# Attention scores rebuilt as half-array row-tiled products over a shared head layout, with the dilated-attention steps rescheduled

A Trainium2 kernel in Tile, reviewed for correctness before it was run.

## The reference

~~~python
import jax, jax.numpy as jnp
from jax import lax
import numpy as np
D_MODEL = 1024
BATCH = 1
SEQ = 256
DEPTH = 1
HEAD_DIM = 64
MOBA_HEADS = 8
MOBA_BLOCK = 256
MOBA_TOPK = 3
MOBA_QCHUNK = 128
MOBA_W = MOBA_HEADS * HEAD_DIM
DIL_GROUPS = ((128, 1), (512, 4), (2048, 16))
DIL_HEADS_PER_GROUP = 4
DIL_HEADS = DIL_HEADS_PER_GROUP * len(DIL_GROUPS)
DIL_W = DIL_HEADS * HEAD_DIM
DIL_OUT_W = DIL_HEADS_PER_GROUP * HEAD_DIM
CONV_WIDTH = 512
CONV_K = 3
N_BRANCH = 3
SPLIT_SIZES = (MOBA_W, MOBA_W, MOBA_W, DIL_W, DIL_W, DIL_W,
               CONV_WIDTH, CONV_WIDTH, CONV_WIDTH, N_BRANCH * D_MODEL)
IN_COLS = sum(SPLIT_SIZES)
D_FF = 2816
FFN_CONV_K = 3
DN_ALPHA = (2 * DEPTH) ** 0.25
DN_BETA = (8 * DEPTH) ** -0.25
LN_EPS = 1e-5
kernel_name = "hybrid_moba_dilated_shortconv_deepnorm"
def layer_norm(x, g, b):
    xf = x.astype(jnp.float32)
    mu = jnp.mean(xf, axis=-1, keepdims=True)
    var = jnp.mean(jnp.square(xf - mu), axis=-1, keepdims=True)
    return ((xf - mu) * lax.rsqrt(var + LN_EPS)).astype(x.dtype) * g + b
def causal_dwconv(u, w):
    k = w.shape[0]
    s = u.shape[1]
    up = jnp.pad(u, ((0, 0), (k - 1, 0), (0, 0)))
    y = up[:, k - 1:k - 1 + s] * w[0]
    for j in range(1, k):
        y = y + up[:, k - 1 - j:k - 1 - j + s] * w[j]
    return y
def moba_attention(q, k, v):
    b, s, h, dh = q.shape
    nb = -(-s // MOBA_BLOCK)
    sp = nb * MOBA_BLOCK
    pad = ((0, 0), (0, sp - s), (0, 0), (0, 0))
    q, k, v = (jnp.pad(t, pad).transpose(0, 2, 1, 3) for t in (q, k, v))
    kb = k.reshape(b, h, nb, MOBA_BLOCK, dh)
    vb = v.reshape(b, h, nb, MOBA_BLOCK, dh)
    scale = HEAD_DIM ** -0.5
    kmean = jnp.mean(kb, axis=3)
    gate = jnp.einsum('bhsd,bhnd->bhsn', q, kmean).astype(jnp.float32)
    q_blk = jnp.arange(sp) // MOBA_BLOCK
    past = jnp.arange(nb)[None, :] < q_blk[:, None]
    gate = jnp.where(past, gate, -jnp.inf)
    n_sel = max(1, min(MOBA_TOPK, nb - 1))
    _, sel = lax.top_k(gate, n_sel)
    sel_valid = sel < q_blk[:, None]
    nc = sp // MOBA_QCHUNK
    qc_len = MOBA_QCHUNK
    def to_chunks(t):
        t = t.reshape(b, h, nc, qc_len, *t.shape[3:])
        return jnp.moveaxis(t, 2, 0)
    bi = jnp.arange(b)[:, None, None, None]
    hi = jnp.arange(h)[None, :, None, None]
    n_g = n_sel * MOBA_BLOCK
    def chunk_attn(args):
        qc, selc, validc, c = args
        q_pos = c * qc_len + jnp.arange(qc_len)
        blk = (c * qc_len) // MOBA_BLOCK
        kg = kb[bi, hi, selc]
        vg = vb[bi, hi, selc]
        ko = lax.dynamic_index_in_dim(kb, blk, axis=2, keepdims=False)
        vo = lax.dynamic_index_in_dim(vb, blk, axis=2, keepdims=False)
        s_sel = jnp.einsum('bhqd,bhqknd->bhqkn', qc, kg).astype(jnp.float32) * scale
        s_sel = jnp.where(validc[..., None], s_sel, -jnp.inf).reshape(b, h, qc_len, n_g)
        s_own = jnp.einsum('bhqd,bhnd->bhqn', qc, ko).astype(jnp.float32) * scale
        k_pos = blk * MOBA_BLOCK + jnp.arange(MOBA_BLOCK)
        s_own = jnp.where(k_pos[None, :] <= q_pos[:, None], s_own, -jnp.inf)
        p = jax.nn.softmax(jnp.concatenate([s_sel, s_own], axis=-1), axis=-1).astype(v.dtype)
        p_sel = p[..., :n_g].reshape(b, h, qc_len, n_sel, MOBA_BLOCK)
        return (jnp.einsum('bhqkn,bhqknd->bhqd', p_sel, vg)
                + jnp.einsum('bhqn,bhnd->bhqd', p[..., n_g:], vo))
    out = lax.map(chunk_attn, (to_chunks(q), to_chunks(sel), to_chunks(sel_valid),
                               jnp.arange(nc)))
    out = jnp.moveaxis(out, 0, 2).reshape(b, h, sp, dh)[:, :, :s]
    return out.transpose(0, 2, 1, 3).reshape(b, s, h * dh)
def dilated_group_attention(q, k, v, window, dilation):
    b, s, h, dh = q.shape
    span = window // dilation
    blk = span
    l = s // dilation
    nb = -(-l // blk)
    lp = nb * blk
    scale = HEAD_DIM ** -0.5
    def split(t):
        t = t.reshape(b, l, dilation, h, dh).transpose(0, 2, 3, 1, 4)
        return jnp.pad(t, ((0, 0), (0, 0), (0, 0), (0, lp - l), (0, 0)))
    def band(t):
        tb = t.reshape(b, dilation, h, nb, blk, dh)
        prev = jnp.pad(tb, ((0, 0), (0, 0), (0, 0), (1, 0), (0, 0), (0, 0)))[:, :, :, :-1]
        return jnp.concatenate([prev, tb], axis=4)
    qs, ks, vs = split(q), split(k), split(v)
    qb = qs.reshape(b, dilation, h, nb, blk, dh)
    kb, vb = band(ks), band(vs)
    sc = jnp.einsum('brhnqd,brhnkd->brhnqk', qb, kb).astype(jnp.float32) * scale
    q_pos = jnp.arange(nb)[:, None, None] * blk + jnp.arange(blk)[None, :, None]
    k_pos = jnp.arange(nb)[:, None, None] * blk - blk + jnp.arange(2 * blk)[None, None, :]
    dist = q_pos - k_pos
    mask = (dist >= 0) & (dist <= span) & (k_pos >= 0)
    sc = jnp.where(mask, sc, -jnp.inf)
    lse = jax.nn.logsumexp(sc, axis=-1)
    p = jnp.exp(sc - lse[..., None]).astype(v.dtype)
    o = jnp.einsum('brhnqk,brhnkd->brhnqd', p, vb)
    def merge(t):
        t = t.reshape(b, dilation, h, lp, *t.shape[5:])[:, :, :, :l]
        t = jnp.moveaxis(t, 3, 1)
        return t.reshape(b, s, h, *t.shape[4:])
    return merge(o), merge(lse)
def dilated_mixture(q, k, v):
    b, s = q.shape[:2]
    outs, lses = [], []
    for g, (window, dilation) in enumerate(DIL_GROUPS):
        hs = slice(g * DIL_HEADS_PER_GROUP, (g + 1) * DIL_HEADS_PER_GROUP)
        o, lse = dilated_group_attention(q[:, :, hs], k[:, :, hs], v[:, :, hs], window, dilation)
        outs.append(o)
        lses.append(lse)
    wts = jax.nn.softmax(jnp.stack(lses, axis=0), axis=0).astype(q.dtype)
    out = jnp.einsum('gbsh,gbshd->bshd', wts, jnp.stack(outs, axis=0))
    return out.reshape(b, s, DIL_OUT_W)
def mixer_sublayer(x, w_in, w_short_conv, w_moba_proj, w_dil_proj, w_conv_proj, w_mix_out):
    b, s, _ = x.shape
    split_points = tuple(int(i) for i in np.cumsum(SPLIT_SIZES)[:-1])
    qa, ka, va, qd, kd, vd, b_gate, c_gate, hc, gate_logits = jnp.split(
        x @ w_in, split_points, axis=-1)
    heads = lambda t, n: t.reshape(b, s, n, HEAD_DIM)
    y_moba = moba_attention(heads(qa, MOBA_HEADS), heads(ka, MOBA_HEADS), heads(va, MOBA_HEADS))
    y_conv = b_gate * causal_dwconv(c_gate * hc, w_short_conv)
    y_dil = dilated_mixture(heads(qd, DIL_HEADS), heads(kd, DIL_HEADS), heads(vd, DIL_HEADS))
    gates = jax.nn.sigmoid(gate_logits).reshape(b, s, N_BRANCH, D_MODEL)
    merged = (gates[:, :, 0] * (y_moba @ w_moba_proj)
              + gates[:, :, 1] * (y_conv @ w_conv_proj)
              + gates[:, :, 2] * (y_dil @ w_dil_proj))
    return merged @ w_mix_out
def conv_ffn_sublayer(x, w_up, w_ffn_conv, b_ffn_conv, w_down):
    u = causal_dwconv(x @ w_up, w_ffn_conv) + b_ffn_conv
    gate, val = jnp.split(u, 2, axis=-1)
    return (jax.nn.silu(gate) * val) @ w_down
def setup_inputs(seed: int = 0) -> dict:
    key = jax.random.key(seed)
    ks = jax.random.split(key, 16)
    nrm = lambda k, shape, sc: jax.random.normal(k, shape, jnp.float32) * sc
    L = DEPTH
    return {
        "x": nrm(ks[0], (BATCH, SEQ, D_MODEL), 1.0),
        "w_in": nrm(ks[1], (L, D_MODEL, IN_COLS), D_MODEL ** -0.5),
        "w_short_conv": nrm(ks[2], (L, CONV_K, CONV_WIDTH), CONV_K ** -0.5),
        "w_moba_proj": nrm(ks[3], (L, MOBA_W, D_MODEL), MOBA_W ** -0.5),
        "w_dil_proj": nrm(ks[4], (L, DIL_OUT_W, D_MODEL), DIL_OUT_W ** -0.5),
        "w_conv_proj": nrm(ks[5], (L, CONV_WIDTH, D_MODEL), CONV_WIDTH ** -0.5),
        "w_mix_out": nrm(ks[6], (L, D_MODEL, D_MODEL), DN_BETA * D_MODEL ** -0.5),
        "ln1_g": 1.0 + nrm(ks[7], (L, D_MODEL), 0.02),
        "ln1_b": nrm(ks[8], (L, D_MODEL), 0.02),
        "w_up": nrm(ks[9], (L, D_MODEL, 2 * D_FF), D_MODEL ** -0.5),
        "w_ffn_conv": nrm(ks[10], (L, FFN_CONV_K, 2 * D_FF), FFN_CONV_K ** -0.5),
        "b_ffn_conv": nrm(ks[11], (L, 2 * D_FF), 0.02),
        "w_down": nrm(ks[12], (L, D_FF, D_MODEL), DN_BETA * D_FF ** -0.5),
        "ln2_g": 1.0 + nrm(ks[13], (L, D_MODEL), 0.02),
        "ln2_b": nrm(ks[14], (L, D_MODEL), 0.02),
    }
def reference(x, w_in, w_short_conv, w_moba_proj, w_dil_proj, w_conv_proj, w_mix_out,
              ln1_g, ln1_b, w_up, w_ffn_conv, b_ffn_conv, w_down, ln2_g, ln2_b):
    for l in range(DEPTH):
        mix = mixer_sublayer(x, w_in[l], w_short_conv[l], w_moba_proj[l], w_dil_proj[l],
                             w_conv_proj[l], w_mix_out[l])
        x = layer_norm(DN_ALPHA * x + mix, ln1_g[l], ln1_b[l])
        ffn = conv_ffn_sublayer(x, w_up[l], w_ffn_conv[l], b_ffn_conv[l], w_down[l])
        x = layer_norm(DN_ALPHA * x + ffn, ln2_g[l], ln2_b[l])
    return x
_drawn_inputs = setup_inputs
def setup_inputs(seed=0):
    import zlib
    import numpy as np
    out = dict(_drawn_inputs(seed))
    spreads = {}
    factors = {'ln1_g': 2.75, 'ln1_b': 2.862, 'b_ffn_conv': 7.015, 'ln2_g': 2.738, 'ln2_b': 2.873}
    for name, (base, spread) in spreads.items():
        noise = np.random.default_rng([zlib.crc32(name.encode()), seed]).standard_normal(out[name].shape)
        drawn = base * np.exp(spread * noise) if base else spread * noise
        out[name] = __import__('jax').numpy.asarray(drawn.astype(out[name].dtype))
    for name, factor in factors.items():
        out[name] = (out[name] * factor).astype(out[name].dtype)
    return out
~~~

## The kernel before

This version passed the check below.

~~~python
from contextlib import ExitStack
import concourse.bass as bass
import concourse.tile as tile
from concourse import mybir
from concourse._compat import with_exitstack
F32 = mybir.dt.float32
F32R = mybir.dt.float32r
I32 = mybir.dt.int32
BF16 = mybir.dt.bfloat16
AF = mybir.ActivationFunctionType
OP = mybir.AluOpType
P = 128
T = 256
D = 1024
KT = D // P
DFF = 2816
NJ = DFF // P
ALPHA = 2.0 ** 0.25
EPS = 1e-5
NEG = -(2.0 ** 100)
BIG = 3.0e38
MOBA_Q, MOBA_K, MOBA_V = 0, 512, 1024
DIL_Q, DIL_K, DIL_V = 1536, 2304, 3072
CONV_B, CONV_C, CONV_H = 3840, 4352, 4864
GATE = 5376
RAW = 3
B2 = 61
WARM = 7
@with_exitstack
def trunk(ctx: ExitStack, tc, x, w_in, w_short_conv, w_moba_proj, w_dil_proj, w_conv_proj, w_mix_out,
          ln1_g, ln1_b, w_up, w_ffn_conv, b_ffn_conv, w_down, ln2_g, ln2_b, out):
    nc = tc.nc
    x = x[0]
    out = out[0]
    (w_in, w_short_conv, w_moba_proj, w_dil_proj, w_conv_proj, w_mix_out, w_up, w_ffn_conv,
     w_down) = (w[0] for w in (w_in, w_short_conv, w_moba_proj, w_dil_proj, w_conv_proj, w_mix_out,
                               w_up, w_ffn_conv, w_down))
    const = ctx.enter_context(tc.tile_pool(name="const", bufs=1))
    act = ctx.enter_context(tc.tile_pool(name="act", bufs=1))
    ps = ctx.enter_context(tc.tile_pool(name="ps", bufs=1, space=bass.MemoryType.PSUM))
    serial = [0]
    def fresh(name):
        serial[0] += 1
        return f"{name}{serial[0]}"
    def buf(dt=F32, shape=(P, 512)):
        return act.tile(list(shape), dt, tag="b2", name=fresh("b"), bufs=B2)
    def acc(shape=(P, 512)):
        return ps.tile(list(shape), F32, tag="acc", name=fresh("acc"), bufs=3)
    def att(shape=(P, 512)):
        return ps.tile(list(shape), F32, tag="att", name=fresh("att"), bufs=5)
    blocks = []
    def block(*parts):
        blocks.append(parts)
    def kview(w, c0, c1, k0=0, k1=None):
        k1 = w.shape[0] // P if k1 is None else k1
        return w[k0 * P:k1 * P, c0:c1].rearrange("(k p) c -> p k c", p=P)
    def columns(base, n):
        for b in range(n):
            c = base + 256 * b
            block(kview(w_in, c, c + 256))
    def wide(base):
        for k in (0, 4):
            block(kview(w_in, base, base + 512, k, k + 4))
    for k in (0, 4):
        block(kview(w_in, DIL_Q, DIL_Q + 512, k, k + 4))
    columns(DIL_Q + 512, 1)
    columns(DIL_K, 3)
    wide(DIL_V)
    columns(DIL_V + 512, 1)
    wide(MOBA_V)
    for b in range(2):
        columns(CONV_C + 256 * b, 1)
        columns(CONV_H + 256 * b, 1)
        columns(MOBA_Q + 256 * b, 1)
        columns(MOBA_K + 256 * b, 1)
    columns(CONV_B, 2)
    for c in range(0, D, 512):
        for g in range(3):
            wide(GATE + g * D + c)
        block(kview(w_dil_proj, c, c + 512), kview(w_conv_proj, c, c + 512, 0, 2))
        block(kview(w_conv_proj, c, c + 512, 2, 4), kview(w_moba_proj, c, c + 512, 0, 2))
        block(kview(w_moba_proj, c, c + 512, 2, 4))
    for b in range(4):
        block(kview(w_mix_out, 0, D, 2 * b, 2 * b + 2))
    for j in range(0, NJ + 2, 2):
        if j < NJ:
            block(kview(w_up, j * P, j * P + 256))
            block(kview(w_up, DFF + j * P, DFF + j * P + 256))
        for i in {2: (), 4: (0, 2)}.get(j, (j - 2,) if j else ()):
            block(kview(w_down, 0, D, i, i + 2))
    loads, pieces, ready, loading = [], [], [], [None]
    used, lead = [0], [10]
    def load_next(between=None):
        i = len(loads)
        if i >= len(blocks):
            return
        r = act.tile([P, 2048], F32, tag="raw", name=fresh("raw"), bufs=RAW)
        at = 0
        for p in blocks[i]:
            k, c = p.shape[1:]
            step = 1 if i < 2 else 2 if i == 2 else k
            for k0 in range(0, k, step):
                if between:
                    between(i * 4 + k0)
                n = step * c
                loading[0] = nc.sync.dma_start(r[:, at:at + n].rearrange("p (k c) -> p k c", c=c), p[:, k0:k0 + step, :])
                at += n
        loads.append(r)
        pieces.extend((r, c, c + 512 == at) for c in range(0, at, 512))
    def prep(n=1):
        for _ in range(n):
            i = len(ready)
            if i >= min(len(pieces), used[0] + lead[0]):
                return
            r, c, last = pieces[i]
            h, l = buf(F32R), buf(F32R)
            split(r[:, c:c + 512], h, l)
            ready.append((h, l))
            if last:
                load_next()
    def take(n):
        i = used[0]
        assert len(ready) >= i + n, (len(ready), i, n)
        return ready[i:i + n]
    def behind(last, f, *args):
        if last is None:
            return f(*args)
        with tc.issue_after(last.ins):
            return f(*args)
    in_order = [None]
    def split(src, h, l):
        if in_order:
            in_order[0] = behind(in_order[0], nc.scalar.copy, h, src)
        else:
            nc.scalar.copy(h, src)
        nc.vector.tensor_sub(l, src, h.bitcast(F32))
    side, late = [], []
    def tick(n, consume=None, ahead=1):
        used[0] += n
        while late:
            late.pop(0)()
        prep(n + ahead)
        if consume:
            consume()
        if side:
            side.pop(0)()
    warm = const.tile([P, 512], BF16, name="warm")
    nc.vector.memset(warm, 0.0)
    wps = acc()
    def warmed(n, c):
        for i in range(n):
            last = nc.tensor.matmul(wps[:, :c], warm[:, :P], warm[:, :c], start=True, stop=True)
        return last
    warmed(WARM, 512)
    xs = act.tile([P, 2, D], F32, tag="xs", name="xs", bufs=2)
    xv = x.rearrange("(t p) c -> p t c", p=P)
    def load_x(k):
        if k % 2 == 0:
            c = slice(k * P, (k + 2) * P)
            nc.sync.dma_start(xs[:, :, c], xv[:, :, c])
    for i in range(RAW):
        load_next(load_x if i < 2 else None)
    ident = const.tile([P, P], F32, name="ident")
    diff = const.tile([P, P], I32, name="diff")
    nc.gpsimd.iota(diff, pattern=[[-1, P]], base=0, channel_multiplier=1)
    nc.vector.tensor_scalar(ident, diff, 0.0, None, op0=OP.is_equal)
    xT = act.tile([P, KT, 2, T], F32R, tag="xT", name="xT")
    xTh, xTl = xT[:, :, 0, :], xT[:, :, 1, :]
    def transpose_x(k, k1):
        p = att((P, k1 - k, T))
        for a in range(k1 - k):
            for t in range(2):
                i = nc.tensor.transpose(p[:, a, t * P:(t + 1) * P], xs[:, t, (k + a) * P:(k + a + 1) * P], ident)
        split(p, xTh[:, k:k1, :], xTl[:, k:k1, :])
        return i
    def mm3(o, ah, al, bh, bl, first, last):
        nc.tensor.matmul(o, ah, bh, start=first, stop=False)
        nc.tensor.matmul(o, ah, bl, start=False, stop=False)
        nc.tensor.matmul(o, al, bh, start=False, stop=last)
    def cut(w, k, c0, c1):
        c = (k % 2) * 256
        return [t[:, c + c0:c + c1] for t in w[k // 2]]
    def project(consume, xh=xTh, xl=xTl, ahead=1):
        w = take(4)
        for c in range(2):
            o = acc((P, T))
            for k in range(KT):
                mm3(o, *cut(w, k, c * P, c * P + P), xh[:, k, :], xl[:, k, :], k == 0, k == KT - 1)
            tick(2, lambda: consume(c, o), ahead)
    def project_wide(consume, xT):
        w = take(4)
        for c in range(2):
            o = acc((P, 2, T))
            f = o.rearrange("p a t -> p (a t)")
            for k in range(KT):
                wh, wl = cut(w, k, c * P, c * P + P)
                nc.tensor.matmul(f, wh, xT[:, k, :, :].rearrange("p a t -> p (a t)"), start=k == 0, stop=False)
                nc.tensor.matmul(o[:, 1, :], wl, xT[:, k, 0, :], start=False, stop=k == KT - 1)
            tick(2, lambda: consume(c, o))
    def summed(o):
        s = buf(F32, (P, T))
        nc.scalar.copy(s, o[:, 1, :])
        nc.vector.tensor_add(s, o[:, 0, :], s)
        return s
    def by_tokens(xs, n, consume, ahead=1):
        o = [acc() for _ in range(2)]
        for k in range(0, n, 2):
            w = take(2)
            for i in range(2):
                xh, xl = xs(k + i)
                for t in range(2):
                    s = slice(t * P, (t + 1) * P)
                    mm3(o[t], xh[:, s], xl[:, s], *w[i], k + i == 0, k + i == n - 1)
            tick(2, (lambda: [consume(t, o[t]) for t in range(2)]) if k == n - 2 else None, ahead)
    def of_x(k):
        return xTh[:, k, :], xTl[:, k, :]
    def project_tokens():
        vs = [(buf(F32R, (P, 2, 256)), buf(F32R, (P, 2, 256))) for _ in range(2)]
        def consume(t, o):
            for i, (vh, vl) in enumerate(vs):
                split(o[:, 256 * i:256 * i + 256], vh[:, t, :], vl[:, t, :])
        by_tokens(of_x, KT, consume)
        return vs
    def project_tokens_half():
        w = take(4)
        vh, vl = buf(F32R, (P, 2, 256)), buf(F32R, (P, 2, 256))
        for t in range(2):
            s = slice(t * P, (t + 1) * P)
            o = acc((P, T))
            for k in range(KT):
                mm3(o, xTh[:, k, s], xTl[:, k, s], *cut(w, k, 0, 256), k == 0, k == KT - 1)
            tick(2, lambda: split(o, vh[:, t, :], vl[:, t, :]))
        return vh, vl
    HALF = (slice(0, 64), slice(64, 128))
    def queries(store):
        def consume(c, o):
            q = buf(F32R, (P, 2, T))
            for a in range(2):
                s = HALF[a]
                nc.scalar.copy(q[s, a, :], o[s, :])
            for a in range(2):
                s, n = HALF[a], HALF[1 - a]
                nc.vector.tensor_sub(q[n, a, :], o[s, :], q.bitcast(F32)[s, a, :])
            store.append(q)
        return consume
    def keys(store):
        def consume(c, o):
            k, kl = buf(F32R, (P, 2, T)), buf(F32R, (P, 2, T))
            for a in range(2):
                nc.gpsimd.memset(kl.bitcast(F32)[HALF[1 - a], a, :], 0.0)
            for a in range(2):
                s, n = HALF[a], HALF[1 - a]
                nc.scalar.copy(k[s, a, :], o[s, :])
                if a:
                    nc.scalar.copy(k[n, a, :], o[s, :])
            for a in range(2):
                s, n = HALF[a], HALF[1 - a]
                if not a:
                    nc.vector.tensor_copy(k[n, a, :], o[s, :])
                nc.vector.tensor_sub(kl[s, a, :], o[s, :], k.bitcast(F32)[s, a, :])
            store.append((k, kl))
        return consume
    def scores(o, q, k, a, t):
        qt = q[:, a, t * P:(t + 1) * P]
        for i in range(2):
            nc.tensor.matmul(o, qt, k[i][:, a, :], start=i == 0, stop=i == 1)
    def exponentials(e, parts):
        n = len(parts)
        st = act.tile([P, 5], F32, tag="st", name=fresh("st"), bufs=16)
        for i, (o, s, m) in enumerate(parts):
            nc.vector.tensor_tensor_reduce(o, s, m, -0.125, BIG if i == 0 else st[:, i - 1:i], OP.add, OP.min,
                                           st[:, i:i + 1])
        nc.scalar.activation(e, e, AF.Exp, bias=st[:, n - 1:n], scale=-1.0, accum_out=st[:, 3:4])
        return e, st
    def normalized(e, st):
        nc.vector.reciprocal(st[:, 4:5], st[:, 3:4])
        nc.vector.tensor_scalar(e, e, st[:, 4:5], None, op0=OP.mult)
    def turned(blks):
        n = len(blks)
        p = att((P, 4, P))
        for i, b in enumerate(blks):
            nc.tensor.transpose(p[:, i, :], b, ident)
        h, l = buf(F32R, (P, 4, P)), buf(F32R, (P, 4, P))
        split(p[:, :n, :], h[:, :n, :], l[:, :n, :])
        return h, l
    def etiles():
        return (act.tile([P, 768], F32, tag="e1", name=fresh("e1"), bufs=3),
                act.tile([P, 384], F32, tag="e0", name=fresh("e0"), bufs=3))
    def values(vs, ps, c):
        o = att((P, 2, T))
        cs = slice(c * P, (c + 1) * P)
        n = len(vs)
        for g, ((vh, vl), (p0, p1)) in enumerate(zip(vs, ps)):
            p0h, p0l = (t.rearrange("p a c -> p (a c)") for t in p0)
            mm3(o.rearrange("p a c -> p (a c)"), vh[:, 0, cs], vl[:, 0, cs], p0h, p0l, g == 0, False)
            mm3(o[:, :, P:], vh[:, 1, cs], vl[:, 1, cs], p1[0], p1[1], False, g == n - 1)
        return o
    def outputs(o, y):
        for a in range(2):
            s = HALF[a]
            split(o[s, a, :], y[0][s, :], y[1][s, :])
    def dilated(c, dq, dk, dv, y):
        es, ps, en = {}, {}, []
        def score(a):
            x, y, z = (att((P, 2, T)) for _ in range(3))
            q, k = [dq[g][c] for g in range(3)], [dk[g][c] for g in range(3)]
            for i, (o, g, t) in enumerate(((x[:, 0, :], 0, 1), (x[:, 1, :], 1, 1), (y[:, 0, :], 2, 1),
                                           (y[:, 1, :], 0, 0), (z[:, 0, :], 1, 0), (z[:, 1, :], 2, 0))):
                scores(o, q[g], k[g], a, t)
            e1, e0 = es[a] = etiles()
            f = "p g t c -> p (g t c)"
            en.append(exponentials(e1, [(e1[:, 0:512], x.rearrange("p a b -> p (a b)"), mask1[:, 0:2].rearrange(f)),
                                        (e1[:, 512:768], y[:, 0, :], mask1[:, 2:3].rearrange(f))]))
            en.append(exponentials(e0, [(e0[:, 0:P], y[:, 1, 0:P], mask1[:, 0, 1, :]),
                                        (e0[:, P:].rearrange("p (g c) -> p g c", g=2), z[:, :, 0:P],
                                         mask1[:, 1:3, 1, :])]))
        def normal():
            while en:
                normalized(*en.pop(0))
        def second():
            normal()
            score(1)
        def turn0():
            e1 = {(a, i): es[a][0][:, i * P:(i + 1) * P] for a in range(2) for i in range(6)}
            e0 = {(a, i): es[a][1][:, i * P:(i + 1) * P] for a in range(2) for i in range(3)}
            for g in range(3):
                ps[g] = [turned([e0[0, g], e1[0, 2 * g], e0[1, g], e1[1, 2 * g]]), None]
        def turn1():
            e1 = {(a, i): es[a][0][:, i * P:(i + 1) * P] for a in range(2) for i in range(6)}
            h, l = turned([e1[0, 1], e1[1, 1], e1[0, 3], e1[1, 3]])
            for g in range(2):
                ps[g][1] = h[:, 2 * g:2 * g + 2, :], l[:, 2 * g:2 * g + 2, :]
            h, l = turned([e1[0, 5], e1[1, 5]])
            ps[2][1] = h[:, 0:2, :], l[:, 0:2, :]
        def value():
            ps["o"] = values(dv, [ps[g] for g in range(3)], c)
        return [lambda: score(0), second, normal, turn0, turn1, value, lambda: outputs(ps["o"], y)]
    def moba(c, q, k, v, y):
        es, en, ps = [], [], []
        def score():
            e1, e0 = etiles()
            es.extend((e1, e0))
            for a in range(2):
                o = att((P, 2, T))
                for t in range(2):
                    scores(o[:, t, :], q[c], k[c], a, t)
                e = e1[:, a * T:a * T + T], e0[:, a * P:a * P + P]
                en.append(exponentials(e[0], [(e[0], o[:, 1, :], maskm.rearrange("p a c -> p (a c)"))]))
                en.append(exponentials(e[1], [(e[1], o[:, 0, 0:P], maskm[:, 1, :])]))
        def normal():
            while en:
                normalized(*en.pop(0))
        def turn():
            e1, e0 = es
            p0 = turned([e0[:, 0:P], e1[:, 0:P], e0[:, P:2 * P], e1[:, 2 * P:3 * P]])
            h, l = turned([e1[:, P:2 * P], e1[:, 3 * P:4 * P]])
            ps.append((p0, (h[:, 0:2, :], l[:, 0:2, :])))
        def value():
            ps.append(values([v], ps, c))
        return [score, normal, turn, value, lambda: outputs(ps[1], y)]
    def both(*fs):
        return lambda: [f() for f in fs]
    mask1 = const.tile([P, 3, 2, P], F32, name="mask1")
    maskm = const.tile([P, 2, P], F32, name="maskm")
    causal = maskm[:, 1, :]
    nc.vector.memset(maskm[:, 0, :], 0.0)
    nc.vector.tensor_scalar(causal, diff, 0.0, NEG, op0=OP.is_lt, op1=OP.mult)
    nc.vector.tensor_scalar(mask1[:, 0, 0, :], diff, 0.0, NEG, op0=OP.is_gt, op1=OP.mult)
    nc.vector.tensor_copy(mask1[:, 0, 1, :], causal)
    rem = buf(I32, (P, P))
    for g, m in ((1, 3), (2, 15)):
        nc.vector.tensor_single_scalar(rem, diff, m, op=OP.bitwise_and)
        nc.vector.tensor_scalar(mask1[:, g, 0, :], rem, 0.0, NEG, op0=OP.is_gt, op1=OP.mult)
        nc.vector.tensor_add(mask1[:, g, 1, :], mask1[:, g, 0, :], causal)
    sconv = const.tile([P, 3, 4], F32, name="sconv")
    fconv = const.tile([P, 4, 2 * NJ], F32, name="fconv")
    def rows(v, name):
        t = const.tile([P, D], F32, tag=name, name=fresh(name))
        with tc.issue_after(loading[0].ins):
            nc.sync.dma_start(t, v[0:1, :].to_broadcast([P, D]))
        return t
    row1, row2 = buf(F32, (P, P)), buf(F32, (P, 4, P))
    def small_loads():
        nc.sync.dma_start(row1[0:12], w_short_conv.rearrange("j (t c) -> (j t) c", c=P))
        for j in range(3):
            nc.sync.dma_start(row2[0:2 * NJ, j, :], w_ffn_conv[j].rearrange("(t c) -> t c", c=P))
        nc.sync.dma_start(row2[0:2 * NJ, 3, :], b_ffn_conv[0].rearrange("(t c) -> t c", c=P))
    def small_weights():
        p = att()
        n = 2 * NJ
        nc.tensor.transpose(p[:, 0:12], row1[0:12], ident[0:12, 0:12])
        for j in range(4):
            nc.tensor.transpose(p[:, 64 + n * j:64 + n * j + n], row2[0:n, j, :], ident[0:n, 0:n])
        nc.vector.tensor_copy(sconv.rearrange("p j t -> p (j t)"), p[:, 0:12])
        nc.vector.tensor_copy(fconv.rearrange("p j t -> p (j t)"), p[:, 64:64 + 4 * n])
    dq, dk, dv = [[], [], []], [[], [], []], []
    o = [(acc if c < 2 else att)((P, T)) for c in range(4)]
    def first_products(k, part):
        w = ready[k]
        xt, i = ((xTh, 0), (xTl, 0), (xTh, 1))[part]
        for c in range(4):
            last = nc.tensor.matmul(o[c], w[i][:, c * P:c * P + P], xt[:, k, :], start=k + part == 0,
                                    stop=k == KT - 1 and i == 1)
        if part == 2:
            used[0] += 1
            prep(1 if used[0] > 4 else 0)
        return last
    turns = {(0, 0): ((0, 1), (1, 2)), (1, 0): ((2, 4),), (3, 0): ((4, 6),), (5, 0): ((6, 8),)}
    last = None
    for k in range(KT):
        for part in range(3):
            for k0, k1 in turns.get((k, part), ()):
                last = behind(last, transpose_x, k0, k1)
                prep(k1 - k0)
            if k + part == 0:
                last = behind(last, warmed, 5, 256)
            last = behind(last, first_products, k, part)
    in_order.clear()
    for g in range(2):
        q = queries(dq[g])
        for c in range(2):
            q(c, o[2 * g + c])
            prep()
    for g in range(2, 3):
        project(queries(dq[g]), ahead=0)
    small_loads()
    for g in range(3):
        project(keys(dk[g]), ahead=0)
    assert not side
    yd = [buf(F32R, (P, 2, T)) for _ in range(2)]
    p, q = (dilated(c, dq, dk, dv, [t[:, c, :] for t in yd]) for c in range(2))
    side += [p[0], p[1], p[2], q[0], p[3], p[4], q[1], p[5], both(q[2], small_weights), p[6], q[3], q[4], q[5], q[6]]
    dv.extend(project_tokens())
    dv.append(project_tokens_half())
    mv = project_tokens()
    gB, bB = rows(ln1_g, "gB"), rows(ln1_b, "bB")
    conv, ymT = [], []
    for b in range(2):
        u, v = buf(F32, (P, 2, T)), buf(F32, (P, 2, T))
        def conv_c(c, o):
            nc.scalar.copy(u[:, c, :], o)
        def conv_h(c, o):
            nc.vector.tensor_mul(u[:, c, :], o, u[:, c, :])
            ch = 2 * b + c
            nc.vector.tensor_scalar(v[:, c, :], u[:, c, :], sconv[:, 0, ch:ch + 1], None, op0=OP.mult)
            for j in (1, 2):
                nc.vector.scalar_tensor_tensor(v[:, c, j:], u[:, c, :T - j], sconv[:, j, ch:ch + 1], v[:, c, j:],
                                               op0=OP.mult, op1=OP.add)
        project(conv_c)
        project(conv_h)
        conv.append(v)
        mq, mk = [], []
        project(queries(mq), ahead=0)
        project(keys(mk), ahead=0)
        ym = [buf(F32R, (P, 2, T)) for _ in range(2)]
        ymT.append(ym)
        p, q = (moba(c, mq, mk, mv[b], [t[:, c, :] for t in ym]) for c in range(2))
        side += [p[0], both(p[1], q[0]), both(p[2], q[1]), both(p[3], q[2]), both(p[4], q[3]), q[4]]
    ycT = []
    for b in range(2):
        v = conv[b]
        h, l = buf(F32R, (P, 2, T)), buf(F32R, (P, 2, T))
        def conv_b(c, o):
            nc.vector.tensor_mul(v[:, c, :], o, v[:, c, :])
            late.append(lambda v=v, h=h, l=l: split(v[:, c, :], h[:, c, :], l[:, c, :]))
        project(conv_b)
        ycT.append((h, l))
    merged = []
    for d in range(2):
        gs = []
        for g in range(3):
            s = [buf(F32), buf(F32)]
            by_tokens(of_x, KT, lambda t, o: nc.scalar.activation(s[t], o, AF.Sigmoid))
            gs.append(s)
        assert not side
        h, l = ([buf(F32R, (P, 2, T)) for _ in range(2)] for _ in range(2))
        def turn_m(t, gs=gs, h=h, l=l):
            p = att((P, 4, P))
            for i in range(4):
                nc.tensor.transpose(p[:, i, :], gs[2][t][:, i * P:(i + 1) * P], ident)
            for i in range(2):
                split(p[:, 2 * i:2 * i + 2, :], h[i][:, :, t * P:(t + 1) * P], l[i][:, :, t * P:(t + 1) * P])
        for g, n, ys in ((2, 2, [yd]), (1, 4, ycT), (0, 4, ymT)):
            def merge(t, o):
                nc.vector.tensor_mul(gs[g][t], o, gs[g][t])
                if g < 2:
                    nc.vector.tensor_add(gs[2][t], gs[2][t], gs[g][t])
            by_tokens(lambda k: [y[:, k % 2, :] for y in ys[k // 2]], n, merge)
        side += [lambda f=turn_m: f(0), lambda f=turn_m: f(1)]
        merged.extend(zip(h, l))
    half_c = const.tile([P, 1], F32, name="half_c")
    nc.vector.memset(half_c, -0.5)
    def residual(r, res, o, st, i, c0, c1, scale=ALPHA):
        nc.vector.scalar_tensor_tensor(r[:, c0:c1], res[:, c0:c1], scale, o, op0=OP.mult, op1=OP.add)
        nc.vector.bn_stats(st[:, i, :], r[:, c0:c1])
    def norm(r, st, gB, bB, ends, done=lambda c0, c1: None):
        mv = act.tile([P, 4], F32, tag="mv", name=fresh("mv"), bufs=2)
        nc.vector.bn_aggr(mv[:, 0:2], st.rearrange("p a b -> p (a b)"))
        nc.vector.tensor_scalar(mv[:, 2:3], mv[:, 1:2], EPS, None, op0=OP.add)
        nc.gpsimd.tensor_tensor(mv[:, 3:4], mv[:, 2:3], half_c, op=OP.pow)
        for c0 in range(0, D, 512):
            s = slice(c0, c0 + 512)
            nc.vector.scalar_tensor_tensor(r[:, s], r[:, s], mv[:, 0:1], gB[:, s], op0=OP.subtract, op1=OP.mult)
        for c0, c1 in zip((0,) + ends, ends):
            s = slice(c0, c1)
            nc.vector.scalar_tensor_tensor(r[:, s], r[:, s], mv[:, 3:4], bB[:, s], op0=OP.mult, op1=OP.add)
            done(c0, c1)
    def row_products(o, a, w, k, t, c0, c1, first, last):
        ah, al = (v[:, k, t * P:(t + 1) * P] for v in a)
        wh, wl = (v[:, c0 % 512:c0 % 512 + c1 - c0] for v in w[2 * k + c0 // 512])
        mm3(o, ah, al, wh, wl, first, last)
    def sums(ends1):
        res = []
        for ends in ((0, 512, 1024), ends1):
            res.append([(c0, c1, att((P, c1 - c0))) for c0, c1 in zip(ends, ends[1:])])
        return res
    def finish(o, t, parts, r, res, between=lambda: None, begun=()):
        st = act.tile([P, len(o), 6], F32, tag="bn", name=fresh("bn"), bufs=2)
        rows_of = [(a, w, k) for a, w in parts for k in range(2)]
        todo = [(n, i) for n in range(len(rows_of)) for i in range(len(o))]
        if t:
            todo.sort(key=lambda x: x[1])
        for n, i in todo:
            c0, c1, p = o[i]
            row_products(p, *rows_of[n], t, c0, c1, n == 0 and i in begun, n == len(rows_of) - 1)
            if n == len(rows_of) - 1:
                residual(r, *((r, p, st, i, c0, c1, 1.0) if i in begun else (res, p, st, i, c0, c1)))
            if i == len(o) - 1 and n % 2:
                between()
        return st
    x1 = act.tile([P, 2, D], F32, tag="xs", name="x1", bufs=2)
    x1T = act.tile([P, KT, 2, T], F32R, tag="xT", name="x1T")
    x1Th, x1Tl = x1T[:, :, 0, :], x1T[:, :, 1, :]
    def turn_x1(t, half):
        p = acc((P, 4, P))
        s = slice(half * 4, half * 4 + 4)
        for i in range(4):
            k = half * 4 + i
            nc.tensor.transpose(p[:, i, :], x1[:, t, k * P:(k + 1) * P], ident)
        split(p, x1Th[:, s, t * P:(t + 1) * P], x1Tl[:, s, t * P:(t + 1) * P])
    nothing = lambda *a: None
    mo = sums((0, 512, 768, 1024))
    w = take(4)
    for t in range(2):
        for c0, c1, p in mo[t]:
            for k in range(2):
                row_products(p, merged[0], w, k, t, c0, c1, k == 0, False)
        tick(2)
    assert not side
    wm = []
    for b in (1, 2, 3):
        while len(ready) < used[0] + 4:
            prep()
        wm.append((merged[b], take(4)))
        used[0] += 4
    st = finish(mo[0], 0, wm, x1[:, 0, :], xs[:, 0, :], lambda: prep(3))
    norm(x1[:, 0, :], st, gB, bB, (512, D))
    passed = []
    def between():
        passed.append(prep(1))
        if len(passed) == 2:
            turn_x1(0, 0)
            turn_x1(0, 1)
    st = finish(mo[1], 1, wm, x1[:, 1, :], xs[:, 1, :], between)
    norm(x1[:, 1, :], st, gB, bB, (512, D))
    def taps(v, o, ch):
        w = [fconv[:, j, ch:ch + 1] for j in range(4)]
        nc.scalar.activation(v, o, AF.Identity, bias=w[3], scale=w[0])
        for j in (1, 2):
            nc.vector.scalar_tensor_tensor(v[:, j:], o[:, :T - j], w[j], v[:, j:], op0=OP.mult, op1=OP.add)
    def hidden(j):
        vg, vv = buf(F32, (P, 2, T)), buf(F32, (P, 2, T))
        h, l = buf(F32R, (P, 2, T)), buf(F32R, (P, 2, T))
        def gate(c, o):
            taps(vg[:, c, :], o, j + c)
            late.append(lambda: nc.scalar.activation(vg[:, c, :], vg[:, c, :], AF.Silu))
        def value(c, o):
            taps(vv[:, c, :], o, NJ + j + c)
            nc.vector.tensor_mul(vg[:, c, :], vg[:, c, :], vv[:, c, :])
            late.append(lambda: split(vg[:, c, :], h[:, c, :], l[:, c, :]))
        return gate, value, (h, l)
    lead[0] = 14
    while len(ready) < used[0] + 8:
        prep()
    w = take(8)
    u = []
    for t in range(2):
        o = acc()
        s = slice(t * P, (t + 1) * P)
        for k in range(KT):
            for i in range(2):
                mm3(o[:, 256 * i:256 * i + 256], x1Th[:, k, s], x1Tl[:, k, s], *cut(w[4 * i:4 * i + 4], k, 0, 256),
                    k + i == 0, k + i == KT)
        b = buf()
        if t == 0:
            turn_x1(1, 0)
            turn_x1(1, 1)
        nc.scalar.copy(b, o)
        u.append(b)
        tick(4, ahead=4)
    gate0, value0, h0 = hidden(0)
    def first_up(i, c):
        o = att((P, T))
        for t in range(2):
            nc.tensor.transpose(o[:, t * P:(t + 1) * P], u[t][:, (2 * i + c) * P:(2 * i + c + 1) * P], ident)
        (gate0, value0)[i](c, o)
    side += [lambda i=i, c=c: first_up(i, c) for i in range(2) for c in range(2)]
    dn = sums((0, 512, 1024))
    pend = [h0]
    for j in range(2, NJ, 2):
        gate, value, h = hidden(j)
        project_wide(lambda c, o: gate(c, summed(o)), x1T)
        project_wide(lambda c, o: value(c, summed(o)), x1T)
        while 2 < j < NJ - 2 and pend:
            w = take(4)
            for t in range(2):
                if t and j == NJ - 4:
                    held = (pend[0], w)
                    tick(2)
                    break
                for c0, c1, p in dn[t]:
                    for k in range(2):
                        row_products(p, pend[0], w, k, t, c0, c1, pend[0] is h0 and k == 0,
                                     t == k == 1 and c0 == 512 and j == NJ - 6)
                tick(2)
            pend.pop(0)
        pend.append(h)
    while late:
        late.pop(0)()
    while len(ready) < len(pieces):
        used[0] += 1
        prep()
    parts = [held, (pend[0], ready[-8:-4]), (pend[1], ready[-4:])]
    r2 = act.tile([P, 2, D], F32, tag="xs", name="r2", bufs=2)
    gB, bB = rows(ln2_g, "gB"), rows(ln2_b, "bB")
    c0, c1, p = dn[1].pop()
    nc.vector.scalar_tensor_tensor(r2[:, 1, c0:c1], x1[:, 1, c0:c1], ALPHA, p, op0=OP.mult, op1=OP.add)
    dn[1] += [(c, c + 256, acc((P, 256))) for c in (512, 768)]
    for t in range(2):
        st = finish(dn[t], t, parts[1 - t:], r2[:, t, :], x1[:, t, :], begun=(1, 2) if t else ())
        norm(r2[:, t, :], st, gB, bB, (512, 768, D),
             lambda c0, c1: nc.sync.dma_start(out[t * P:(t + 1) * P, c0:c1], r2[:, t, c0:c1]))
_INS = ['x', 'w_in', 'w_short_conv', 'w_moba_proj', 'w_dil_proj', 'w_conv_proj', 'w_mix_out', 'ln1_g', 'ln1_b',
        'w_up', 'w_ffn_conv', 'b_ffn_conv', 'w_down', 'ln2_g', 'ln2_b']
_OUTS = [((1, T, D), 'float32')]
def kernel(**inputs):
    import numpy as _np
    import concourse.bacc as _bacc
    from concourse.bass_utils import run_bass_kernel_spmd as _run
    nc = _bacc.Bacc("TRN2", target_bir_lowering=False, num_devices=1)
    arrays, args = {}, []
    for name in _INS:
        a = _np.ascontiguousarray(inputs[name])
        arrays[f"in_{name}_dram"] = a
        args.append(nc.dram_tensor(f"in_{name}_dram", a.shape, mybir.dt.from_np(a.dtype), kind="ExternalInput").ap())
    for i, (shape, dtype) in enumerate(_OUTS):
        dt = mybir.dt.from_np(_np.dtype(dtype))
        args.append(nc.dram_tensor(f"out_{i}_dram", shape, dt, kind="ExternalOutput").ap())
    with tile.TileContext(nc) as tc:
        trunk(tc, *args)
    r = _run(nc, [arrays], core_ids=[0])
    return r.results[0]["out_0_dram"]
~~~

## The change

The change replaces the separate query and key layouts with a single high/low split per head pair, so the duplicated key halves and zero fills disappear. Scores become three 64-row matmuls per head. The two heads of a pair are issued alternately on the two halves of the array into different PSUM banks, and key columns past the causal block are skipped. Both heads of a dilated pair are now scored in one step, so the list of side steps is shortened and rearranged around the value projections.

~~~diff
--- before.py
+++ after.py
@@ -231,40 +231,20 @@
                 mm3(o, xTh[:, k, s], xTl[:, k, s], *cut(w, k, 0, 256), k == 0, k == KT - 1)
             tick(2, lambda: split(o, vh[:, t, :], vl[:, t, :]))
         return vh, vl
     HALF = (slice(0, 64), slice(64, 128))
-    def queries(store):
+    def heads(store):
         def consume(c, o):
-            q = buf(F32R, (P, 2, T))
-            for a in range(2):
-                s = HALF[a]
-                nc.scalar.copy(q[s, a, :], o[s, :])
-            for a in range(2):
-                s, n = HALF[a], HALF[1 - a]
-                nc.vector.tensor_sub(q[n, a, :], o[s, :], q.bitcast(F32)[s, a, :])
-            store.append(q)
+            b = buf(F32R, (P, 2, T))
+            split(o, b[:, 0, :], b[:, 1, :])
+            store.append(b)
         return consume
-    def keys(store):
-        def consume(c, o):
-            k, kl = buf(F32R, (P, 2, T)), buf(F32R, (P, 2, T))
-            for a in range(2):
-                nc.gpsimd.memset(kl.bitcast(F32)[HALF[1 - a], a, :], 0.0)
-            for a in range(2):
-                s, n = HALF[a], HALF[1 - a]
-                nc.scalar.copy(k[s, a, :], o[s, :])
-                if a:
-                    nc.scalar.copy(k[n, a, :], o[s, :])
-            for a in range(2):
-                s, n = HALF[a], HALF[1 - a]
-                if not a:
-                    nc.vector.tensor_copy(k[n, a, :], o[s, :])
-                nc.vector.tensor_sub(kl[s, a, :], o[s, :], k.bitcast(F32)[s, a, :])
-            store.append((k, kl))
-        return consume
-    def scores(o, q, k, a, t):
-        qt = q[:, a, t * P:(t + 1) * P]
-        for i in range(2):
-            nc.tensor.matmul(o, qt, k[i][:, a, :], start=i == 0, stop=i == 1)
+    def scores(todo):
+        for row in todo:
+            for i, j in ((0, 0), (1, 0), (0, 1)):
+                for o, q, k, a, t in row:
+                    n = (t + 1) * P
+                    nc.tensor.matmul(o, q[HALF[a], i, n - P:n], k[HALF[a], j, :n], start=i + j == 0, stop=j == 1)
     def exponentials(e, parts):
         n = len(parts)
         st = act.tile([P, 5], F32, tag="st", name=fresh("st"), bufs=16)
         for i, (o, s, m) in enumerate(parts):
@@ -300,27 +280,29 @@
             s = HALF[a]
             split(o[s, a, :], y[0][s, :], y[1][s, :])
     def dilated(c, dq, dk, dv, y):
         es, ps, en = {}, {}, []
-        def score(a):
-            x, y, z = (att((P, 2, T)) for _ in range(3))
+        def score():
+            x, y = ([att((P, 2, T)) for _ in range(2)] for _ in range(2))
+            z = att((P, 2, P))
             q, k = [dq[g][c] for g in range(3)], [dk[g][c] for g in range(3)]
-            for i, (o, g, t) in enumerate(((x[:, 0, :], 0, 1), (x[:, 1, :], 1, 1), (y[:, 0, :], 2, 1),
-                                           (y[:, 1, :], 0, 0), (z[:, 0, :], 1, 0), (z[:, 1, :], 2, 0))):
-                scores(o, q[g], k[g], a, t)
-            e1, e0 = es[a] = etiles()
+            at = [{(0, 1): x[a][:, 0, :], (1, 1): x[a][:, 1, :], (2, 1): y[a][:, 0, :], (0, 0): y[a][:, 1, 0:P],
+                   (1, 0): y[a][:, 1, P:], (2, 0): z[:, a, :]} for a in range(2)]
+            scores([[(at[a][gt[a]], q[gt[a][0]], k[gt[a][0]], a, gt[a][1]) for a in range(2)]
+                    for gt in (((0, 1), (0, 1)), ((1, 1), (1, 1)), ((2, 1), (2, 1)),
+                               ((2, 0), (0, 0)), ((0, 0), (1, 0)), ((1, 0), (2, 0)))])
             f = "p g t c -> p (g t c)"
-            en.append(exponentials(e1, [(e1[:, 0:512], x.rearrange("p a b -> p (a b)"), mask1[:, 0:2].rearrange(f)),
-                                        (e1[:, 512:768], y[:, 0, :], mask1[:, 2:3].rearrange(f))]))
-            en.append(exponentials(e0, [(e0[:, 0:P], y[:, 1, 0:P], mask1[:, 0, 1, :]),
-                                        (e0[:, P:].rearrange("p (g c) -> p g c", g=2), z[:, :, 0:P],
-                                         mask1[:, 1:3, 1, :])]))
+            for a in range(2):
+                e1, e0 = es[a] = etiles()
+                en.append(exponentials(e1, [(e1[:, 0:512], x[a].rearrange("p a b -> p (a b)"),
+                                             mask1[:, 0:2].rearrange(f)),
+                                            (e1[:, 512:768], y[a][:, 0, :], mask1[:, 2:3].rearrange(f))]))
+                en.append(exponentials(e0, [(e0[:, 0:T].rearrange("p (g c) -> p g c", g=2),
+                                             y[a][:, 1, :].rearrange("p (g c) -> p g c", g=2), mask1[:, 0:2, 1, :]),
+                                            (e0[:, T:], z[:, a, :], mask1[:, 2, 1, :])]))
         def normal():
             while en:
                 normalized(*en.pop(0))
-        def second():
-            normal()
-            score(1)
         def turn0():
             e1 = {(a, i): es[a][0][:, i * P:(i + 1) * P] for a in range(2) for i in range(6)}
             e0 = {(a, i): es[a][1][:, i * P:(i + 1) * P] for a in range(2) for i in range(3)}
             for g in range(3):
@@ -333,18 +315,17 @@
             h, l = turned([e1[0, 5], e1[1, 5]])
             ps[2][1] = h[:, 0:2, :], l[:, 0:2, :]
         def value():
             ps["o"] = values(dv, [ps[g] for g in range(3)], c)
-        return [lambda: score(0), second, normal, turn0, turn1, value, lambda: outputs(ps["o"], y)]
+        return [score, normal, turn0, turn1, value, lambda: outputs(ps["o"], y)]
     def moba(c, q, k, v, y):
         es, en, ps = [], [], []
         def score():
             e1, e0 = etiles()
             es.extend((e1, e0))
-            for a in range(2):
-                o = att((P, 2, T))
-                for t in range(2):
-                    scores(o[:, t, :], q[c], k[c], a, t)
+            os = [att((P, 2, T)) for _ in range(2)]
+            scores([[(os[a][:, t, :(t + 1) * P], q[c], k[c], a, t) for a in range(2)] for t in range(2)])
+            for a, o in enumerate(os):
                 e = e1[:, a * T:a * T + T], e0[:, a * P:a * P + P]
                 en.append(exponentials(e[0], [(e[0], o[:, 1, :], maskm.rearrange("p a c -> p (a c)"))]))
                 en.append(exponentials(e[1], [(e[1], o[:, 0, 0:P], maskm[:, 1, :])]))
         def normal():
@@ -357,8 +338,9 @@
             ps.append((p0, (h[:, 0:2, :], l[:, 0:2, :])))
         def value():
             ps.append(values([v], ps, c))
         return [score, normal, turn, value, lambda: outputs(ps[1], y)]
+    nothing = lambda *a: None
     def both(*fs):
         return lambda: [f() for f in fs]
     mask1 = const.tile([P, 3, 2, P], F32, name="mask1")
     maskm = const.tile([P, 2, P], F32, name="maskm")
@@ -416,21 +398,21 @@
                 last = behind(last, warmed, 5, 256)
             last = behind(last, first_products, k, part)
     in_order.clear()
     for g in range(2):
-        q = queries(dq[g])
+        q = heads(dq[g])
         for c in range(2):
             q(c, o[2 * g + c])
             prep()
     for g in range(2, 3):
-        project(queries(dq[g]), ahead=0)
+        project(heads(dq[g]), ahead=0)
     small_loads()
     for g in range(3):
-        project(keys(dk[g]), ahead=0)
+        project(heads(dk[g]), ahead=0)
     assert not side
     yd = [buf(F32R, (P, 2, T)) for _ in range(2)]
     p, q = (dilated(c, dq, dk, dv, [t[:, c, :] for t in yd]) for c in range(2))
-    side += [p[0], p[1], p[2], q[0], p[3], p[4], q[1], p[5], both(q[2], small_weights), p[6], q[3], q[4], q[5], q[6]]
+    side += [p[0], nothing, p[1], p[2], both(p[3], q[0]), p[4], both(q[1], p[5]), small_weights, q[2], q[3], q[4], q[5]]
     dv.extend(project_tokens())
     dv.append(project_tokens_half())
     mv = project_tokens()
     gB, bB = rows(ln1_g, "gB"), rows(ln1_b, "bB")
@@ -449,10 +431,10 @@
         project(conv_c)
         project(conv_h)
         conv.append(v)
         mq, mk = [], []
-        project(queries(mq), ahead=0)
-        project(keys(mk), ahead=0)
+        project(heads(mq), ahead=0)
+        project(heads(mk), ahead=0)
         ym = [buf(F32R, (P, 2, T)) for _ in range(2)]
         ymT.append(ym)
         p, q = (moba(c, mq, mk, mv[b], [t[:, c, :] for t in ym]) for c in range(2))
         side += [p[0], both(p[1], q[0]), both(p[2], q[1]), both(p[3], q[2]), both(p[4], q[3]), q[4]]
@@ -537,9 +519,8 @@
         for i in range(4):
             k = half * 4 + i
             nc.tensor.transpose(p[:, i, :], x1[:, t, k * P:(k + 1) * P], ident)
         split(p, x1Th[:, s, t * P:(t + 1) * P], x1Tl[:, s, t * P:(t + 1) * P])
-    nothing = lambda *a: None
     mo = sums((0, 512, 768, 1024))
     w = take(4)
     for t in range(2):
         for c0, c1, p in mo[t]:
~~~

## The check

The check is the build for the chip, then a run in the instruction-level simulator with its race detector on. The run must end, and the outputs must be finite and agree with the reference within bounds. The ways it can end:

A. it passes
B. a data race: two accesses to the same memory (SBUF, PSUM or DRAM) that nothing orders, a PSUM bank conflict among them
C. a semaphore race: a wait that different increments can meet, or an increment or clear that is not ordered with a wait and can change what the wait sees
D. deadlock or hang: instructions wait on each other for ever, whether the build finds the cycle, the simulator stops, or the run times out
E. NaN or inf turns up in an output or on the way
F. wrong values: finite, but they differ from the reference by more than the check allows
G. a read of memory that was never written or still holds another tile's data, or an access out of bounds
H. the build refuses the kernel: no space, an operand or instruction that the hardware rules do not allow, or a check of the builder such as low-precision accumulation
I. the chip stops the program with an error

## The review, before the run

**Score arithmetic: safe.** `heads` stores high in `b[:, 0, :]` and low in `b[:, 1, :]`. The pairs `((0, 0), (1, 0), (0, 1))` give qh·kh + ql·kh + qh·kl, the same three terms as before. Both operands start at partition 0 or 64 and have 64 rows. `n = (t + 1) * P` selects queries `n-P:n` and keys `:n`, so t=0 writes 128 columns and t=1 writes 256. Every reader stays inside that: `y[a][:, 1, :]` is filled by (0,0) and (1,0), and moba reads only `o[:, 0, 0:P]` for t=0.

**PSUM groups and collisions: safe.** The Trainium skill's PSUM page says a starting matmul clears the written bits of its whole bank, and that two row tiles must not write one bank at the same time. Within each row the two heads use different banks: x0/x1, x0/x1, y0/y1, z/y1, y0/y1, y0/z. Groups sharing a bank run one after another. The tile `z` is written by head 0 in row 4 and by head 1 in row 6, with row 5 between them on both halves.

**Slots: safe.** One dilated `score` takes five `att` tiles, exactly `bufs=5`. They are freed by reductions that need only `st`, `e1` and `e0`. `q[0]` needs two `e1` tiles while p holds two of three. The fourth waits for p's `turn1` transposes, which precede `q[0]` inside `both(p[3], q[0])`. The `b2` demand falls, since keys now use one tile instead of two.

**Masks and softmax layout: safe.** `e0[:, 0:T]` takes groups 0 and 1 with `mask1[:, 0:2, 1, :]`, and `e0[:, T:]` takes group 2 from `z`. The order matches what `turn0` slices.

**Side schedule against `dv`: the least trusted place.** Each `tick` pops one side entry. In the new list `p[0]` is entry 0, `nothing` 1, `p[1]` 2, `p[2]` 3, `both(p[3], q[0])` 4 and `p[4]` 5. With the shorter return list of `dilated`, `p[4]` is `value`.

`project_tokens()` steps k = 0, 2, 4, 6, so it makes four ticks and pops entries 0 to 3. `dv.extend(...)` then leaves `dv` with two entries, for groups 0 and 1. `project_tokens_half()` makes two ticks, popping entries 4 and 5. The second pop runs `value` while the function is still executing, before `dv.append(project_tokens_half())` can append its result.

So `values(dv, [ps[g] for g in range(3)], c)` receives two value tiles and three probability tiles. Nothing raises: `n = len(vs)` is 2, `zip(vs, ps)` stops at the shorter list, and `g == n - 1` closes the accumulation after group 1. In the old list `value` was `p[5]` at entry 7, popped on the eighth tick, after all three entries existed. The second pair's `value`, `q[4]` at entry 10, is still late enough.

For c = 0, half of the dilated output channels lose the dilation-16 group's contribution, although its exponentials were in the normaliser. At token 0 each group has one key, so about a third of the expected weight is missing. At late tokens about 16 of 209 keys are lost. Carried through the projection, gate, `w_mix_out` and LN gain, the error is roughly 0.02 on typical tokens and above 0.1 on the first ones, against outputs of about 2.7. A kernel that pays for three-term fp32r products is presumably held to a much tighter bound.

The output stays finite. The skipped group-2 tiles are written and never read, and every read in `values` is initialised. No unordered access arises, since Tile orders what was actually issued.

**Rest of the schedule.** Twelve entries fit in the fourteen ticks before `heads(mq)`. `small_weights` runs on the eighth tick, before `conv_h` uses `sconv`. The `assert not side` checks hold.

Chances: A 4%, B 2%, C 0.5%, D 2%, E 0.5%, F 87%, G 1%, H 2.5%, I 0.5%.

Forecast: F.

## The result

The version failed with a data race.

~~~text
PsumBankConflict: PSUM bank conflict (core 0): PE WRITE(att127_673) and the earlier PE WRITE(att127_673) both use PSUM bank 4, partitions 0-31, and nothing orders them: the earlier instruction is PE instruction #363 and engine PE is only synchronized with PE instructions through #304. PSUM collision: two Tensor Engine matmuls from different row tiles (stationary operands at SBUF partitions 0 and 64, tiling mode 64x128) write the same PSUM bank quadrant (partitions 0-127 and 0-127) without ordering. The PE array runs different row tiles of one tiling mode concurrently; on trn2 this is NRT error 1004 (PSUM_COLLISION) at 4 or more fp32 columns per matmul and silently wrong sums at 1-2 columns. Order the two with a semaphore wait, or put them on different banks. (neuron-cc's scheduler fences such pairs, in a pass concourse does not run; Tile serializes the accesses to each PSUM bank.)
Prior Instruction I-696 :  PE Matmult out=[dt.float32@att127_673_set:[[256, 128], [1, 128]]] in=[dt.float32r@b101_596_set+256:[[512, 64], [1, 128]], dt.float32r@b62_369_set:[[512, 64], [1, 128]]] start_tensor_calc=False stop_tensor_calc=True tile_size=(64, 128) tile_position=(0, 0) 
Current Instruction I-705 :  PE Matmult out=[dt.float32@att127_673_set+128:[[256, 128], [1, 128]]] in=[dt.float32r@b101_596_set+32768:[[512, 64], [1, 128]], dt.float32r@b62_369_set+32768:[[512, 64], [1, 128]]] start_tensor_calc=True stop_tensor_calc=False tile_size=(64, 128) tile_position=(64, 0) 
~~~

## The repair

A later version passed the same check. Against the failing version:

~~~diff
--- before.py
+++ after.py
@@ -281,24 +281,32 @@
             split(o[s, a, :], y[0][s, :], y[1][s, :])
     def dilated(c, dq, dk, dv, y):
         es, ps, en = {}, {}, []
+        def sixth(a):
+            z = att((P, P))
+            scores([[(z, dq[2][c], dk[2][c], a, 0)]])
+            return z
+        def reduced(a, xy, z):
+            e0 = es[a][1]
+            en.append(exponentials(e0, [(e0[:, 0:T].rearrange("p (g c) -> p g c", g=2),
+                                         xy[1][:, 1, :].rearrange("p (g c) -> p g c", g=2), mask1[:, 0:2, 1, :]),
+                                        (e0[:, T:], z, mask1[:, 2, 1, :])]))
         def score():
-            x, y = ([att((P, 2, T)) for _ in range(2)] for _ in range(2))
-            z = att((P, 2, P))
-            q, k = [dq[g][c] for g in range(3)], [dk[g][c] for g in range(3)]
-            at = [{(0, 1): x[a][:, 0, :], (1, 1): x[a][:, 1, :], (2, 1): y[a][:, 0, :], (0, 0): y[a][:, 1, 0:P],
-                   (1, 0): y[a][:, 1, P:], (2, 0): z[:, a, :]} for a in range(2)]
-            scores([[(at[a][gt[a]], q[gt[a][0]], k[gt[a][0]], a, gt[a][1]) for a in range(2)]
-                    for gt in (((0, 1), (0, 1)), ((1, 1), (1, 1)), ((2, 1), (2, 1)),
-                               ((2, 0), (0, 0)), ((0, 0), (1, 0)), ((1, 0), (2, 0)))])
+            xy = [[att((P, 2, T)) for _ in range(2)] for _ in range(2)]
+            at = [(x[:, 0, :], x[:, 1, :], y[:, 0, :], y[:, 1, 0:P], y[:, 1, P:]) for x, y in xy]
+            scores([[(at[a][i], dq[g][c], dk[g][c], a, t) for a in range(2)]
+                    for i, (g, t) in enumerate(((0, 1), (1, 1), (2, 1), (0, 0), (1, 0)))])
+            z = sixth(0)
             f = "p g t c -> p (g t c)"
-            for a in range(2):
-                e1, e0 = es[a] = etiles()
-                en.append(exponentials(e1, [(e1[:, 0:512], x[a].rearrange("p a b -> p (a b)"),
+            for a, (x, y) in enumerate(xy):
+                e1, _ = es[a] = etiles()
+                en.append(exponentials(e1, [(e1[:, 0:512], x.rearrange("p a b -> p (a b)"),
                                              mask1[:, 0:2].rearrange(f)),
-                                            (e1[:, 512:768], y[a][:, 0, :], mask1[:, 2:3].rearrange(f))]))
-                en.append(exponentials(e0, [(e0[:, 0:T].rearrange("p (g c) -> p g c", g=2),
-                                             y[a][:, 1, :].rearrange("p (g c) -> p g c", g=2), mask1[:, 0:2, 1, :]),
-                                            (e0[:, T:], z[:, a, :], mask1[:, 2, 1, :])]))
+                                            (e1[:, 512:768], y[:, 0, :], mask1[:, 2:3].rearrange(f))]))
+                if a == 0:
+                    reduced(0, xy[0], z)
+            ps["y"] = xy[1]
+        def rest():
+            reduced(1, ps["y"], sixth(1))
         def normal():
             while en:
                 normalized(*en.pop(0))
@@ -316,7 +324,7 @@
             ps[2][1] = h[:, 0:2, :], l[:, 0:2, :]
         def value():
             ps["o"] = values(dv, [ps[g] for g in range(3)], c)
-        return [score, normal, turn0, turn1, value, lambda: outputs(ps["o"], y)]
+        return [score, rest, normal, turn0, turn1, value, lambda: outputs(ps["o"], y)]
     def moba(c, q, k, v, y):
         es, en, ps = [], [], []
         def score():
@@ -411,7 +419,7 @@
     assert not side
     yd = [buf(F32R, (P, 2, T)) for _ in range(2)]
     p, q = (dilated(c, dq, dk, dv, [t[:, c, :] for t in yd]) for c in range(2))
-    side += [p[0], nothing, p[1], p[2], both(p[3], q[0]), p[4], both(q[1], p[5]), small_weights, q[2], q[3], q[4], q[5]]
+    side += [p[0], p[1], p[2], p[3], p[4], q[0], both(q[1], p[5]), p[6], q[2], both(q[3], small_weights), q[4], q[5], q[6]]
     dv.extend(project_tokens())
     dv.append(project_tokens_half())
     mv = project_tokens()
~~~

## Which parts matter

Each of these was run through the same check:

- only the part of the repair at lines 284 to 301 (from `def score():`) of the failing version: was refused by the build ("  line 648, in kernel: with tile.TileContext(nc) as tc:")
- only the part of the repair at lines 414 to 414 (from `side += [p[0], nothing, p[1], p[2], both(p[3], q[0]), p[4], both(q[1],`) of the failing version: was refused by the build ("IndexError: list index out of range /   line 641, in kernel: trunk(tc, *args) /   line 414, in trunk: side += [p[0], p[1], p[2], p[3], p[4], q[0], both(q[1], p[5]), p[6], q[2], both(q[3], small_weights), q[4], q[5], q[6]]")
- the repair without its part at lines 319 to 319 (from `return [score, normal, turn0, turn1, value, lambda: outputs(ps["o"], y`) of the failing version: was refused by the build ("IndexError: list index out of range /   line 649, in kernel: trunk(tc, *args) /   line 422, in trunk: side += [p[0], p[1], p[2], p[3], p[4], q[0], both(q[1], p[5]), p[6], q[2], both(q[3], small_weights), q[4], q[5], q[6]]")
- the repair without its part at lines 414 to 414 (from `side += [p[0], nothing, p[1], p[2], both(p[3], q[0]), p[4], both(q[1],`) of the failing version: was refused by the build ("  line 648, in kernel: with tile.TileContext(nc) as tc:")

## Why

**The bank that two row tiles share.** The failing `score` allocates `z = att((P, 2, P))`. That is 256 fp32 per partition, half of one 2 KiB PSUM bank. Head 0 writes `z[:, 0, :]` and head 1 writes `z[:, 1, :]`.

`scores` takes its operands from `HALF[a]`, so head 0 runs on the row tile at partition 0 and head 1 on the row tile at partition 64. Within a row of the list the two heads always use different banks. Across rows they do not: `((2, 0), (0, 0))` sends head 0 to `z`, and `((1, 0), (2, 0))`, two rows later, sends head 1 to the same bank.

**The message, counted out.** Each row issues six matmuls: three terms, heads alternating.

- The prior instruction, I-696, is head 0's last term of row 4. It reads k at element offset 256 (the low half) and q at offset 0 (the high half), with `stop_tensor_calc=True`. It writes `att127_673` at offset 0, which is `z[:, 0, :]`.
- I-697 is head 1's partner, on `y[1]`. I-698 to I-703 are row 5, and I-704 opens row 6 with head 0 on `y[0]`.
- I-705 is head 1's first term of row 6. Its operands sit at offset 32768 = 64 × 512, which is partition 64, and it has `start_tensor_calc=True`. It writes offset 128, which is `z[:, 1, :]`.

The instruction numbers fit the code exactly. Eight matmuls stand between the two writes, but no wait does: the earlier write is PE instruction #363, and PE is only synchronized with itself through #304. The columns are disjoint, which does not help, because the rule is per bank and quadrant.

The tiles `x[a]` and `y[a]` each belong to one head, so only one row tile writes their banks while those tiles hold them. The same holds for `os[a]` in `moba`.

**What the repair does.** The cure is in lines 284 to 301. `sixth(a)` gives each head its own `z = att((P, P))`, so no bank takes writes from two row tiles while one tile holds it. This removes the shared bank; it does not hide it from the checker.

Two z tiles make six `att` tiles against `bufs=5`. Head 1's z is therefore made in `rest()`, after the reductions that can free four of the five earlier tiles. Lines 319 and 414 carry that new step. Moving the e0 reductions into `reduced` keeps the same masks and the same layout of `e0`.

**What the part runs decide.** All four were refused by the build, so none reached the race detector, and none isolates the fault.

- Two ended in the IndexError at the new side list, which needs seven entries in `dilated`'s return list.
- The other two stopped at `with tile.TileContext(nc) as tc:`, and the excerpt does not give the reason. In the one with lines 284 to 301 alone, `rest` is defined but never called; in the one without line 414, `p[6]` and `q[6]`, the `outputs` steps, are never called.

They show that the parts need each other. That lines 284 to 301 remove the race follows from the code and from the full repair passing.

**A second fault, by reading only.** In the failing version entry 5 of `side` is `p[4]`, which is `value`. It pops on the sixth tick, inside `project_tokens_half()`, before `dv.append` runs. `values` would then zip two value tiles with three probability tiles and drop group 2 for the first head pair.

The new line 414 puts `p[5]`, now `value`, in entry 6. That entry pops on the seventh tick, when `dv` holds three entries. This is unrelated to the reported conflict. No output comparison of the failing version is shown, and a version with the race cured and the old timing of `value` was not run.

## On a chip

The pair breaks a real hardware rule: the Trainium skill's PSUM page says that writes from different row tiles of one tiling mode into one bank and quadrant raise error 1004 at four or more fp32 columns, and these matmuls write 128. Whether these two writes, eight matmuls apart, would overlap in time on a chip is not shown. The dropped dilation group would also give wrong values, by the code alone.

## The review in hindsight

The review forecast F, and the run failed as B. It stated the right rule and even found the guilty tile, then cleared it: "The tile `z` is written by head 0 in row 4 and by head 1 in row 6, with row 5 between them on both halves."

That step treated six intervening matmuls as an order. Distance in the instruction stream is not synchronization between row tiles. Nothing in `scores` or in the tile allocation puts a wait there, and the rule stated in the same paragraph needs something to keep the two writes apart. The list "z/y1 … y0/z" already showed `z` under both heads. Listing writers per bank over all rows, instead of per row, would have shown two tile positions in one bank.

"No unordered access arises, since Tile orders what was actually issued" rested on an assumption that failed here too. The tool shows that Tile placed no wait between these two writes by the Tensor Engine.

The finding behind F, that `value` runs before `dv.append`, holds up when the ticks are counted, and the repaired side list avoids it. No run above shows it, and the bank conflict is what was reported.

## What to carry to other kernels

When matmuls are moved onto half-array row tiles, list for every PSUM bank all the row tiles that write it, across the whole issue order and not only among neighbours. Two row tiles of one tiling mode that write the same PSUM bank quadrant need a wait or an explicit drain between them or separate banks; disjoint columns and a few matmuls in between do not count as order. Do not assume that Tile puts a wait between two writes by the Tensor Engine into one tile.
